# Max-unpool scatter: from Tile pools and automatic synchronisation to fixed buffers, hand-placed semaphores and early input loads

A Trainium2 kernel in Tile, reviewed for correctness before it was run.

## The reference

~~~python
import numpy as np
def setup_inputs():
    batch, channels, h, w = 16, 64, 32, 32
    return {
        "x": np.random.randn(batch, channels, h, w).astype(np.float32),
        "indices": np.random.randint(0, 4, (batch, channels, h, w)).astype(np.int32),
        "kernel_size": 2,
    }
def reference(x: np.ndarray, indices: np.ndarray, kernel_size: int) -> np.ndarray:
    batch, channels, h, w = x.shape
    out_h, out_w = h * kernel_size, w * kernel_size
    output = np.zeros((batch, channels, out_h, out_w), dtype=np.float32)
    for b in range(batch):
        for c in range(channels):
            for i in range(h):
                for j in range(w):
                    idx = indices[b, c, i, j]
                    h_offset = idx // kernel_size
                    w_offset = idx % kernel_size
                    out_i = i * kernel_size + h_offset
                    out_j = j * kernel_size + w_offset
                    output[b, c, out_i, out_j] = x[b, c, i, j]
    return output.astype(np.float32)
import numpy as _np_drawn
_drawn = setup_inputs
def setup_inputs():
    _np_drawn.random.seed(121551394)
    return _drawn()
~~~

## The kernel before

This version passed the check below.

~~~python
from contextlib import ExitStack
import concourse.bass as bass
import concourse.tile as tile
from concourse import bass_utils, mybir
from concourse._compat import with_exitstack
P = 128
@with_exitstack
def kernel_body(
    ctx: ExitStack,
    tc: tile.TileContext,
    x: bass.AP,
    indices: bass.AP,
    kernel_size: bass.AP,
    out: bass.AP,
):
    nc = tc.nc
    assert kernel_size == 2
    B, C, H, W = x.shape
    n_img = B * C
    T = n_img // P
    assert T * P == n_img and C % T == 0
    NG = 4
    G = T // NG
    x_v = x.rearrange("b (ch g t) h w -> g (b ch) (t h w)", g=NG, t=G)
    idx_v = indices.rearrange("b (ch g t) h w -> g (b ch) (t h w)", g=NG, t=G)
    idx_v32 = idx_v.bitcast(mybir.dt.int32)
    out_v = out.rearrange("b (ch g t) oh ow -> g (b ch) (t oh ow)", g=NG, t=G)
    ld = ctx.enter_context(tc.tile_pool(name="ld", bufs=NG))
    st = ctx.enter_context(tc.tile_pool(name="st", bufs=3))
    xs, idxs = [], []
    for g in range(NG):
        x_t = ld.tile([P, G * H * W], mybir.dt.float32, tag="x")
        nc.sync.dma_start(out=x_t[:], in_=x_v[g])
        idx_t = ld.tile([P, 2 * G * H * W], mybir.dt.int32, tag="idx")
        nc.scalar.dma_start(out=idx_t[:], in_=idx_v32[g])
        xs.append(x_t.rearrange("p (t i j) -> p t i j", t=G, j=W))
        idxs.append(
            idx_t.rearrange("p (t i j two) -> p t i j two", t=G, j=W, two=2)[
                :, :, :, :, 0
            ]
        )
    for g in range(NG):
        out_t = st.tile([P, G * 4 * H * W], mybir.dt.float32)
        o_c = out_t.rearrange(
            "p (m i two j wo) -> p m i two j wo", m=G, two=2, wo=2, j=W
        )
        for pidx in range(4):
            nc.vector.scalar_tensor_tensor(
                out=o_c[:, :, :, pidx // 2, :, pidx % 2],
                in0=idxs[g],
                scalar=pidx,
                in1=xs[g],
                op0=mybir.AluOpType.is_equal,
                op1=mybir.AluOpType.mult,
            )
        nc.sync.dma_start(out=out_v[g], in_=out_t[:])
_INS = ['x', 'indices', 'kernel_size']
_OUTS = [((16, 64, 64, 64), 'float32')]
_NUMBERS = {'kernel_size': 2}
def kernel(**inputs):
    import numpy as _np
    import concourse.bacc as _bacc
    import concourse.tile as _tile
    from concourse import mybir as _mybir
    from concourse.bass_utils import run_bass_kernel_spmd as _run
    nc = _bacc.Bacc("TRN2", target_bir_lowering=False, num_devices=1)
    arrays, args = {}, []
    for name in _INS:
        if name in _NUMBERS:
            args.append(_NUMBERS[name])
            continue
        a = _np.ascontiguousarray(inputs[name])
        if a.dtype.kind in "iu":
            a = a.astype(_np.int64)
        arrays[f"in_{name}_dram"] = a
        args.append(nc.dram_tensor(f"in_{name}_dram", a.shape, _mybir.dt.from_np(a.dtype), kind="ExternalInput").ap())
    for i, (shape, dtype) in enumerate(_OUTS):
        dt = _mybir.dt.from_np(_np.dtype(dtype))
        args.append(nc.dram_tensor(f"out_{i}_dram", shape, dt, kind="ExternalOutput").ap())
    with _tile.TileContext(nc) as tc:
        kernel_body(tc, *args)
    r = _run(nc, [arrays], core_ids=[0])
    got = tuple(r.results[0][f"out_{i}_dram"] for i in range(len(_OUTS)))
    return got[0]
~~~

## The change

The kernel scatters each input value into one of four positions of a 2×2 output block by comparing its index with 0..3 and multiplying. This version allocates its SBUF buffers directly, writes its instructions into the program's first block and synchronises them with its own semaphores. The three input loads are placed ahead of the start-up barrier so that they overlap it. The fourth output buffer shares space with the first index buffer, which is spent by then, and every semaphore is brought back to zero at the end.

~~~diff
--- before.py
+++ after.py
@@ -3,8 +3,41 @@
 import concourse.tile as tile
 from concourse import bass_utils, mybir
 from concourse._compat import with_exitstack
 P = 128
+F32 = mybir.dt.float32
+I32 = mybir.dt.int32
+class Program:
+    def __init__(self, nc):
+        self.nc = nc
+        self.block = nc.main_func.blocks[0]
+        self.kernel_block = nc.cur_bb.bb.name
+    def __enter__(self):
+        ins = self.block.instructions
+        self.branches = [i for i in ins if "Branch" in type(i).__name__]
+        n = len(ins) - len(self.branches)
+        assert all("Branch" in type(ins[k]).__name__ for k in range(n, len(ins)))
+        del ins[n:]
+        self.nc.switch_bb(self.block.name, parent=None)
+        self.symbolic = self.nc._always_lower_symbolic_ap
+        self.nc._always_lower_symbolic_ap = False
+        return self
+    def first(self, made):
+        ins = self.block.instructions
+        assert ins[len(ins) - 1].name == made.ins.name
+        moved = ins.pop()
+        at = next(
+            k
+            for k, i in enumerate(ins)
+            if i.engine == moved.engine and isinstance(i, mybir.InstDrain)
+        )
+        ins.insert(at, moved)
+    def __exit__(self, kind, *_):
+        self.nc._always_lower_symbolic_ap = self.symbolic
+        if kind is None:
+            for b in self.branches:
+                self.block.instructions.append(b)
+            self.nc.switch_bb(self.kernel_block, parent=None)
 @with_exitstack
 def kernel_body(
     ctx: ExitStack,
     tc: tile.TileContext,
@@ -20,41 +53,64 @@
     T = n_img // P
     assert T * P == n_img and C % T == 0
     NG = 4
     G = T // NG
-    x_v = x.rearrange("b (ch g t) h w -> g (b ch) (t h w)", g=NG, t=G)
-    idx_v = indices.rearrange("b (ch g t) h w -> g (b ch) (t h w)", g=NG, t=G)
-    idx_v32 = idx_v.bitcast(mybir.dt.int32)
+    HALF = T // 2
+    N = H * W
+    x_v = x.rearrange("b (ch t) h w -> (b ch) (t h w)", t=T)
+    idx_v = indices.rearrange("b (ch g t) h w -> g (b ch) (t h w)", g=2, t=HALF)
+    idx_v32 = idx_v.bitcast(I32)
     out_v = out.rearrange("b (ch g t) oh ow -> g (b ch) (t oh ow)", g=NG, t=G)
-    ld = ctx.enter_context(tc.tile_pool(name="ld", bufs=NG))
-    st = ctx.enter_context(tc.tile_pool(name="st", bufs=3))
-    xs, idxs = [], []
-    for g in range(NG):
-        x_t = ld.tile([P, G * H * W], mybir.dt.float32, tag="x")
-        nc.sync.dma_start(out=x_t[:], in_=x_v[g])
-        idx_t = ld.tile([P, 2 * G * H * W], mybir.dt.int32, tag="idx")
-        nc.scalar.dma_start(out=idx_t[:], in_=idx_v32[g])
-        xs.append(x_t.rearrange("p (t i j) -> p t i j", t=G, j=W))
-        idxs.append(
-            idx_t.rearrange("p (t i j two) -> p t i j two", t=G, j=W, two=2)[
-                :, :, :, :, 0
-            ]
-        )
-    for g in range(NG):
-        out_t = st.tile([P, G * 4 * H * W], mybir.dt.float32)
-        o_c = out_t.rearrange(
-            "p (m i two j wo) -> p m i two j wo", m=G, two=2, wo=2, j=W
-        )
-        for pidx in range(4):
-            nc.vector.scalar_tensor_tensor(
-                out=o_c[:, :, :, pidx // 2, :, pidx % 2],
-                in0=idxs[g],
-                scalar=pidx,
-                in1=xs[g],
-                op0=mybir.AluOpType.is_equal,
-                op1=mybir.AluOpType.mult,
+    x_t = nc.alloc_sbuf_tensor("x_t", [P, T * N], F32).ap()
+    idx_t = [
+        nc.alloc_sbuf_tensor(f"idx_t{g}", [P, 2 * HALF * N], I32).ap()
+        for g in range(2)
+    ]
+    out_t = [
+        nc.alloc_sbuf_tensor(f"out_t{g}", [P, G * 4 * N], F32).ap()
+        for g in range(NG - 1)
+    ]
+    out_t.append(idx_t[0].bitcast(F32))
+    x_in = nc.alloc_semaphore("x_in")
+    idx_in = [nc.alloc_semaphore(f"idx_in{g}") for g in range(2)]
+    made = nc.alloc_semaphore("made")
+    stored = nc.alloc_semaphore("stored")
+    x_c = x_t.rearrange("p (t i j) -> p t i j", t=T, j=W)
+    idx_c = [
+        t.rearrange("p (t i j two) -> p t i j two", t=HALF, j=W, two=2)[:, :, :, :, 0]
+        for t in idx_t
+    ]
+    with Program(nc) as program:
+        program.first(nc.sync.dma_start(out=x_t, in_=x_v).then_inc(x_in, 16))
+        for g in range(2):
+            program.first(
+                nc.scalar.dma_start(out=idx_t[g], in_=idx_v32[g]).then_inc(
+                    idx_in[g], 16
+                )
             )
-        nc.sync.dma_start(out=out_v[g], in_=out_t[:])
+        nc.vector.wait_ge(x_in, 16).then_inc(x_in, -16)
+        for g in range(NG):
+            half, k = g // 2, G * (g % 2)
+            if k == 0:
+                nc.vector.wait_ge(idx_in[half], 16).then_inc(idx_in[half], -16)
+            o_c = out_t[g].rearrange(
+                "p (m i two j wo) -> p m i two j wo", m=G, two=2, wo=2, j=W
+            )
+            for pidx in range(4):
+                op = nc.vector.scalar_tensor_tensor(
+                    out=o_c[:, :, :, pidx // 2, :, pidx % 2],
+                    in0=idx_c[half][:, k : k + G],
+                    scalar=pidx,
+                    in1=x_c[:, G * g : G * (g + 1)],
+                    op0=mybir.AluOpType.is_equal,
+                    op1=mybir.AluOpType.mult,
+                )
+            op.then_inc(made, 1)
+        for g in range(NG):
+            nc.sync.wait_ge(made, g + 1)
+            nc.sync.dma_start(out=out_v[g], in_=out_t[g]).then_inc(stored, 16)
+        nc.sync.sem_inc(made, -NG)
+        nc.sync.wait_ge(stored, 16 * NG).then_inc(stored, -16 * NG)
 _INS = ['x', 'indices', 'kernel_size']
 _OUTS = [((16, 64, 64, 64), 'float32')]
 _NUMBERS = {'kernel_size': 2}
 def kernel(**inputs):
~~~

## The check

The check is the build for the chip, then a run in the instruction-level simulator with its race detector on. The run must end, and the outputs must be finite and agree with the reference within bounds. The ways it can end:

A. it passes
B. a data race: two accesses to the same memory (SBUF, PSUM or DRAM) that nothing orders, a PSUM bank conflict among them
C. a semaphore race: a wait that different increments can meet, or an increment or clear that is not ordered with a wait and can change what the wait sees
D. deadlock or hang: instructions wait on each other for ever, whether the build finds the cycle, the simulator stops, or the run times out
E. NaN or inf turns up in an output or on the way
F. wrong values: finite, but they differ from the reference by more than the check allows
G. a read of memory that was never written or still holds another tile's data, or an access out of bounds
H. the build refuses the kernel: no space, an operand or instruction that the hardware rules do not allow, or a check of the builder such as low-precision accumulation
I. the chip stops the program with an error

## The review, before the run

**Sizes.** T=8, G=2, HALF=4, N=1024. Per partition, `x_t` takes 32 KiB, the two `idx_t` take 64 KiB and the three `out_t` take 96 KiB. The total is 192 KiB, the same as the old pools (32+64+96), and the Trainium skill's SBUF page gives about 208 KiB usable. `idx_t[0].bitcast(F32)` has 8192 elements, exactly `G * 4 * N`.

**Indices.** The partition is b*8+ch in every view. The channel offset is 2g+t in `x_c[:, G * g : G * (g + 1)]` and half*4+k+t in `idx_c[half][:, k : k + G]`. With half=g//2 and k=2*(g%2), the latter is also 2g+t. The store uses the unchanged `out_v`. Element 0 of each int64 pair is the low word, as before.

**Inputs.** The load DMAs write `x_t` and `idx_t`, and only VectorE reads them. `nc.vector.wait_ge(x_in, 16)` precedes the first operation. `wait_ge(idx_in[half], 16)` runs at g=0 and g=2. Groups 1 and 3 read halves already waited for. Each input semaphore has one DMA, one wait at the full 16 and then a decrement on the waiting engine, so no increment can arrive late.

**Outputs.** Four operations per group write disjoint (two, wo) positions and together fill the buffer, so nothing unwritten is stored. Only the fourth carries `op.then_inc(made, 1)`. VectorE is a strict FIFO, so this stands for all four. The sync queue waits `made` ≥ 1, 2, 3, 4 before the matching store. All four increments come from one engine in order, so each threshold names one group.

**Reuse.** `out_t[3]` lies over `idx_t[0]`.
- Its load finished before group 0 began.
- Its readers are the VectorE operations of groups 0 and 1.
- Its writers are the operations of group 3, on the same queue with four whole operations of group 2 between.

This is write-after-read on an in-order engine. No VectorE operation reads what an earlier one wrote, so the same-engine read-after-write hazard does not arise. In group 3, in0 is `idx_t[1]`, so input and output do not overlap. No other output buffer is reused.

**Semaphore ends.** `made` reaches 4, sync waits for 4 and then adds -4. `stored` receives 4×16=64, and its only wait is for 64. Sharing it among four DMAs in flight is therefore safe, and the kernel cannot end before the stores land. The rest return to zero.

**Deadlock.** Loads wait on nothing, VectorE waits on loads only, and sync waits on VectorE and on its own stores. There is no cycle.

**Early loads.** `first` inserts each DMA before the first drain of its engine. The second index load goes directly before that same drain, hence after the first one. The loads touch only their own buffers and semaphores. A preamble that cleared those semaphores would be a hazard, but nothing shown does so, and the hand resets at the end fit a start without a clear.

**Numerics.** The compare and multiply are unchanged. Unselected positions get x*0, a zero of either sign, and the inputs are finite.

**Least trust.** The block surgery in `Program` deserves the least trust. It relies on the branches standing last in the block, on a drain existing for SP and ACT, on `switch_bb` escaping Tile's tracing, and on `then_inc` accepting -16 and -64. If any of these is false, the build stops. The assertions cover the branch layout and the single emitted DMA instruction, and `ins[len(ins) - 1]` looks fitted to the real container. Second is the alias on `idx_t[0]`, should the detector demand a semaphore for same-engine write-after-read.

Chances: A 70%, B 9%, C 5%, D 2%, E 1%, F 2%, G 2%, H 8%, I 1%.

Forecast: A

## The result

The version failed with a data race.

~~~text
RaceCondition: Single-core race (core 0)
WRITE(idx_t0) without proper synchronization with prior op READ(idx_t0) which is DVE instruction #4, but this WRITE is only synchronized with DVE instructions through #0.
Prior Instruction I-63 : DVE TensorScalarPtr out=[dt.float32@out_t0_set+65:[[8192, 128], [128, 64], [2, 32]]] in=[dt.int32@idx_t0_set:[[8192, 128], [2, 2048]], 3, dt.float32@x_t_set:[[8192, 128], [1, 2048]]] op0=AluOpType.is_equal reverse0=False op1=AluOpType.mult reverse1=False apply_transpose=False is_tensor_scalar_addr=False is_scalar_tensor_tensor=True is_tensor_tensor_scan=False negate_second_output=False  update:S[made]++1
Current Instruction I-73 : DVE TensorScalarPtr out=[dt.float32@idx_t0_set:[[8192, 128], [128, 64], [2, 32]]] in=[dt.int32@idx_t1_set+4096:[[8192, 128], [2, 2048]], 0, dt.float32@x_t_set+6144:[[8192, 128], [1, 2048]]] op0=AluOpType.is_equal reverse0=False op1=AluOpType.mult reverse1=False apply_transpose=False is_tensor_scalar_addr=False is_scalar_tensor_tensor=True is_tensor_tensor_scan=False negate_second_output=False 
~~~

## The repair

A later version passed the same check. Against the failing version:

~~~diff
--- before.py
+++ after.py
@@ -92,6 +92,8 @@
             half, k = g // 2, G * (g % 2)
             if k == 0:
                 nc.vector.wait_ge(idx_in[half], 16).then_inc(idx_in[half], -16)
+            if g == NG - 1:
+                nc.vector.wait_ge(made, NG // 2)
             o_c = out_t[g].rearrange(
                 "p (m i two j wo) -> p m i two j wo", m=G, two=2, wo=2, j=W
             )
~~~

## Why

The fault is the pairing of `out_t.append(idx_t[0].bitcast(F32))` with a VectorE queue that never waits for its own completed work. The fourth output buffer is the memory of the first index buffer. Groups 0 and 1 read that memory and group 3 overwrites it, all on VectorE.

The message identifies both operations. I-63 writes `out_t0_set+65`, compares with 3 and carries `update:S[made]++1`, so it is g=0, pidx=3. I-73 reads `idx_t1_set+4096` and `x_t_set+6144` and compares with 0. With k=2 the index offset is 2·1024·2=4096, and 6·1024=6144 is the start of channel 6, so I-73 is g=3, pidx=0. The gap of ten also fits: four operations of group 1, one wait on `idx_in[1]` and four operations of group 2 lie between.

The overlap is real. Per partition, I-63 reads every second 4-byte element from 0 to 4094 of `idx_t0`. I-73 writes elements 128·r+2·c, for r below 64 and c below 32. Rows 0 to 31 fall within I-63's read, so 1024 elements are shared. Group 1 reads from element 4096 upward and shares rows 32 to 63 in the same way. The report names one pair.

Now the ordering. VectorE's only waits before I-73 are `nc.vector.wait_ge(x_in, 16)` and the two executions of `nc.vector.wait_ge(idx_in[half], 16)`. DMAs raise all three of those semaphores. VectorE raises `made`, but only the sync queue waits on it. So the detector knows of no finished VectorE operation when I-73 writes, which is the message's "only synchronized with DVE instructions through #0". It did not take VectorE's program order as ordering for this pair.

The version before used Tile, which generates the semaphores itself, and its output tiles never shared memory with the index tiles. The change brought in the alias and dropped the generated waits together.

The repair is the whole two-line diff. At `if g == NG - 1:`, the line `nc.vector.wait_ge(made, NG // 2)` waits for 2. The second increment of `made` comes from the fourth operation of group 1, and operations complete in order, so all eight readers of `idx_t[0]` have finished before group 3 writes.

The wait adds no cycle, because both increments come from earlier VectorE operations. It cannot miss its value either. `nc.sync.sem_inc(made, -NG)` runs only after sync has seen 4, and the fourth increment comes from group 3, after the new wait. The wait is a true completion order, and the version with it passed the check. The block surgery, the early loads and the closing resets are unchanged and have nothing to do with the fault.

A fourth separate output buffer would have avoided the alias, but it would raise the total from 192 to 224 KiB per partition, above the 208 KiB that the review cites.

The evidence does not settle why the report names I-63 rather than another reader of the buffer. Waiting for 1 would name only group 0's end and leave group 1's reads uncovered (not run).

## On a chip

Harm on a chip is unlikely, but nothing shown measures this case. The Trainium skill's page on VectorE perf modes records stale data for a same-engine read after a write with no semaphore, and says that one intervening DVE operation removes it. Here a write follows a read on a FIFO queue with at least four whole operations between, so the judgement that mainly the checker objects is an inference from that page and the code.

## The review in hindsight

The review found the right place and dismissed it. Under "Reuse" it lists the readers and the writers of `idx_t[0]` correctly, then closes with "This is write-after-read on an in-order engine." In that section it let queue order stand as ordering, which the race detector did not accept.

It added that no VectorE operation reads what an earlier one wrote. That answers the read-after-write hazard and does not order this pair.

The code shows the gap before any run. VectorE's waits name `x_in` and `idx_in` only, both raised by DMAs, and the only waiter on `made` is the sync queue. So no wait on VectorE proves that any VectorE operation has finished, while the code itself places every semaphore.

The review did name the alias as its second least trusted place, "should the detector demand a semaphore for same-engine write-after-read", but gave B only 9% and forecast A. The sizes, index arithmetic, DMA counts and semaphore resets it checked hold, and the repaired version passed with all of them unchanged.

## What to carry to other kernels

When a kernel moves from generated to hand-placed semaphores, list every buffer that is reused or aliased and find, for each overwrite, the wait on the writing engine that proves the earlier readers have finished. Do this also when reader and writer share one engine, because this race detector did not accept queue order even with a whole group of operations between. A semaphore raised by that engine orders nothing on it until the engine waits on it, directly or through another engine's semaphore that was raised after such a wait. Set the count by the last reader: here 2, for the end of the second group.
